# A change to a kernel

A Trainium2 kernel in raw Bass. Each change is traced through the code before it is run; then its result is given, and at the end why.

## The inputs

From the reference program:

~~~python
D_MODEL = 1024
BATCH = 1
SEQ = 256
DEPTH = 1
N_HEADS = 8
HEAD_DIM = 64
ATTN_WIDTH = N_HEADS * HEAD_DIM
ATTN_SCALE = HEAD_DIM ** -0.5
IDX_HEADS = 8
IDX_DIM = 64
IDX_SCALE = (IDX_HEADS ** -0.5) * (IDX_DIM ** -0.5)
TOPK_MAX = 256
Q_BLOCK = 128
CONV_CH = 512
CONV_WIDTH = 31
N_BRANCH = 2
N_BUCKETS = 32
MAX_DISTANCE = 128
N_EXPERTS = 32
TOP_K_EXPERTS = 4
D_EXPERT = 1024
SWIGLU_LIMIT = 7.0
SWIGLU_ALPHA = 1.702
PLE_DIM = 256
LN_EPS = 1e-5
DEEPNORM_ALPHA = (2 * DEPTH) ** 0.25
DEEPNORM_BETA = (8 * DEPTH) ** -0.25
IN_SPLITS = [ATTN_WIDTH, ATTN_WIDTH, ATTN_WIDTH, IDX_HEADS * IDX_DIM, IDX_DIM, IDX_HEADS,
             2 * CONV_CH, D_MODEL, D_MODEL]
IN_COLS = sum(IN_SPLITS)
kernel_name = "hybrid_dsa_conformer_moe_block"
_drawn_inputs = setup_inputs
def setup_inputs(seed: int = 0) -> dict:
    key = jax.random.key(seed)
    ks = jax.random.split(key, 26)
    f32 = jnp.float32
    def nrm(k, shape, fan_in, scale=1.0):
        return jax.random.normal(k, shape, f32) * (scale * fan_in ** -0.5)
    def small(k, shape, s=0.02):
        return jax.random.normal(k, shape, f32) * s
    L = DEPTH
    return {
        "x": jax.random.normal(ks[0], (BATCH, SEQ, D_MODEL), f32),
        "p": jax.random.normal(ks[1], (DEPTH, BATCH, SEQ, PLE_DIM), f32),
        "w_in": nrm(ks[2], (L, D_MODEL, IN_COLS), D_MODEL),
        "b_in": small(ks[3], (L, IN_COLS)),
        "w_o_attn": nrm(ks[4], (L, ATTN_WIDTH, D_MODEL), ATTN_WIDTH),
        "w_dw": nrm(ks[5], (L, CONV_WIDTH, CONV_CH), CONV_WIDTH),
        "b_dw": small(ks[6], (L, CONV_CH)),
        "conv_ln_g": 1.0 + small(ks[7], (L, CONV_CH)),
        "conv_ln_b": small(ks[8], (L, CONV_CH)),
        "w_o_conv": nrm(ks[9], (L, CONV_CH, D_MODEL), CONV_CH),
        "w_out": nrm(ks[10], (L, D_MODEL, D_MODEL), D_MODEL, DEEPNORM_BETA),
        "ln1_g": 1.0 + small(ks[11], (L, D_MODEL)),
        "ln1_b": small(ks[12], (L, D_MODEL)),
        "w_router": nrm(ks[13], (L, D_MODEL, N_EXPERTS), D_MODEL),
        "b_router": small(ks[14], (L, N_EXPERTS), 0.01),
        "w_gate_up": nrm(ks[15], (L, N_EXPERTS, D_MODEL, 2 * D_EXPERT), D_MODEL),
        "b_gate_up": small(ks[16], (L, N_EXPERTS, 2 * D_EXPERT)),
        "w_down": nrm(ks[17], (L, N_EXPERTS, D_EXPERT, D_MODEL), D_EXPERT, DEEPNORM_BETA),
        "b_down": small(ks[18], (L, N_EXPERTS, D_MODEL)),
        "w_ple_gate": nrm(ks[19], (L, D_MODEL, D_MODEL), D_MODEL),
        "w_ple_proj": nrm(ks[20], (L, PLE_DIM, D_MODEL), PLE_DIM, DEEPNORM_BETA),
        "ln2_g": 1.0 + small(ks[21], (L, D_MODEL)),
        "ln2_b": small(ks[22], (L, D_MODEL)),
        "rel_bias": small(ks[23], (N_BUCKETS, N_HEADS), 0.5),
    }
def setup_inputs(seed=0):
    import zlib
    import numpy as np
    out = dict(_drawn_inputs(seed))
    spreads = {}
    factors = {'b_dw': 3.281,
     'conv_ln_g': 4.217,
     'conv_ln_b': 4.547,
     'b_router': 3.382,
     'b_gate_up': 8.0,
     'b_down': 6.627,
     'ln2_g': 2.748,
     'ln2_b': 2.828}
    for name, (base, spread) in spreads.items():
        noise = np.random.default_rng([zlib.crc32(name.encode()), seed]).standard_normal(out[name].shape)
        drawn = base * np.exp(spread * noise) if base else spread * noise
        out[name] = __import__('jax').numpy.asarray(drawn.astype(out[name].dtype))
    for name, factor in factors.items():
        out[name] = (out[name] * factor).astype(out[name].dtype)
    return out
~~~

## The kernel

This version passes the check below. Parts that the changes do not touch are left out, as marked.

~~~python
import concourse.bass as bass
from concourse import mybir
from contextlib import ExitStack
import math
import numpy as np
D, S, P = 1024, 256, 128
NT = S // P
KD = D // P
H, HD = 8, 64
TOPK = min(256, S // 4)
IDX_SCALE = (8 ** -0.5) * (64 ** -0.5)
CW, CC = 31, 512
TAPS = 6
assert (CW - 1) % TAPS == 0
NB = 32
NE, TOPE = 32, 4
PD = 256
CAP = 64
WIDE = 2 * CAP
LIMIT, SW_ALPHA = 7.0, 1.702
EPS = 1e-5
ALPHA = 2 ** 0.25
NEG = -1.0e30
BELOW = -3.0e38
TAKEN = -3.4e38
NOT_THERE = 3.4e38
NMORE = (S - WIDE) // CAP
MORE = NMORE * NE
LIST = NT * P * TOPE // CAP
RANK = 3 * NE + LIST + 1
Q0, K0, V0, QI0 = 0, 512, 1024, 1536
KI0, WI0, CA0, CG0, GA0, GC0, IN_COLS = 2048, 2112, 2120, 2632, 3144, 4168, 5192
NS = 12
ES = 11
SLOT = 2048
PAIR = 2 * SLOT
FRONT = ([("in", QI0, 256), ("in", QI0 + 256, 256), ("in", KI0, 72)]
# ... lines 38 to 43 left out
NF = len(FRONT)
CPE = 6
TILES = ["qi"] * 4 + ["q"] * 4 + ["k"] * 4 + ["a", "a", "g", "g"] * 2 + ["ga"] * 8 + ["gc"] * 8
def rel_bucket_onehot():
    dist = (S - 1) - np.arange(S + P)
    d = np.maximum(dist, 1).astype(np.float32)
    large = 16 + (np.log(d / np.float32(16)) / np.float32(math.log(128 / 16)) * np.float32(16)).astype(np.int32)
    bucket = np.where(dist < 16, dist, np.minimum(large, NB - 1))
    return ((bucket[None, :] == np.arange(NB)[:, None]) & (dist >= 0)[None, :]).astype(np.float32)
def further_passes():
    return np.stack([np.repeat(WIDE + CAP * np.arange(NMORE), NE), np.tile(np.arange(NE), NMORE)], axis=1).astype(np.float32)
class Tally:
    def __init__(self, start=0):
        self.n = start
    def up(self, k=1):
        self.n += k
        return self.n
def program(nc, x, xT, pT, w_in, bT, bki, b_in, w_oa, w_oc, w_out, dwT, convT, ln1T, ln1g, ln1b, w_r, b_r,
            w_gu, bguT, w_dn, b_dn, w_pg, w_pp, ln2g, ln2b, relb, onehot, passes, out, table):
    F32, I32 = mybir.dt.float32, mybir.dt.int32
    ALU, ACT, AX = mybir.AluOpType, mybir.ActivationFunctionType, mybir.AxisListType
    ctx = ExitStack()
    with ctx:
        def sb(name, shape, dt=F32):
            return ctx.enter_context(nc.sbuf_tensor(name, shape, dt))
        def sem(name):
            return ctx.enter_context(nc.semaphore(name))
        ring = sb("ring", [P, NS, SLOT])
        arena = sb("arena", [P, 31575])
        bank = [ctx.enter_context(nc.psum_tensor(f"bank{i}", [P, 512], F32)) for i in range(8)]
        def view(at, n):
            return arena[:, at:at + n]
        x1 = view(0, 2048).rearrange("p (t d) -> p t d", t=NT)
        x_sb = x1
        SC = 2048
        U = CW - 1 + S
# ... lines 80 to 92 left out
        XT = view(SC, 1024).rearrange("p (k q c) -> p k q c", k=KD, q=2)
# ... lines 94 to 102 left out
        EX = 8192
# ... lines 104 to 110 left out
        def wiT_at(t):
            return wiT[:, t * P:(t + 1) * P]
# ... lines 113 to 123 left out
        NC = P // H
# ... lines 125 to 128 left out
        ident, upper, ones = view(o, P), view(o + 2 * P, P), view(o + 3 * P, P)
# ... lines 130 to 146 left out
        NEP = NE + 2
# ... lines 148 to 159 left out
        stats4 = view(o + 1895, 48).rearrange("p (t a b) -> p t a b", t=NT, a=4)
        assert o + 1943 + 512 <= 31575
        relb_sb = sb("relb_sb", [NB, H])
        wr_sb = sb("wr_sb", [P, KD, NE])
        sel = sb("sel", [P, 4 * CAP])[:, :].rearrange("p (t q c) -> p t q c", t=NT, q=2)
        ln1_col = sb("ln1_col", [P, 2 * KD])
        route_sum = sb("route_sum", [P, 2 * NE])
        route_bias = view(EX + 20224, KD * NE).rearrange("p (k e) -> p k e", k=KD)
        picked = sb("picked", [P, NT, NE])
        more = sb("more", [1, LIST + 1], I32)
        wide = sb("wide", [1, NE], I32)
        total = [[bank[2 * t + n] for n in range(2)] for t in range(NT)]
        gate_sum, up_sum, gate_turned, up_turned = bank[4], bank[5], bank[6], bank[7]
        e_in = [sem(f"expert_slot{i}_in") for i in range(ES)]
        more_out = sem("more_out")
        arrived = [sem(f"slot{i}_arrived") for i in range(NS)]
        chunk_used = sem("chunk_used")
        small_in, late_in = sem("small_in"), sem("late_in")
        xT_in, x_in = [sem(f"xT_in{i}") for i in range(4)], sem("x_in")
        first_in = [sem(f"first_in{i}") for i in range(4)]
        warm_ready, no_index = sem("warm_ready"), sem("no_index")
        relb_in, relb_copied = sem("relb_in"), sem("relb_copied")
        tab_out, bias_in, ln_in = sem("tab_out"), sem("bias_in"), sem("ln_in")
        bias_masked = sem("bias_masked")
        consts = sem("consts")
        pool_chain = sem("pool_chain")
        v_chain = sem("v_chain")
        tile_done, tile_out = sem("tile_done"), sem("tile_out")
        wi_done, wi_out, ki_out, wiT_out = sem("wi_done"), sem("wi_out"), sem("ki_out"), sem("wiT_out")
        dots_done, relu_out, relu_used = sem("dots_done"), sem("relu_out"), sem("relu_used")
        score_masked = sem("score_masked")
# ... lines 191 to 233 left out
        def wslot(i):
            return ring[:, i % NS, :]
        def w_view(i):
            what, _, n = FRONT[i]
            kt = 4 if what in ("oa", "oc") else KD
            return wslot(i)[:, 0:kt * n].rearrange("p (k c) -> p k c", k=kt)
        src = {"in": w_in, "oa": w_oa, "oc": w_oc, "out": w_out}
        def wait_chunk(eng, i):
            eng.wait_ge(arrived[i % NS], 16 * (i // NS + (i % NS > 0)))
        def front_used(i):
            what, c0, n = FRONT[i]
            if c0 == KI0:
                return wi_done, 1
            if c0 in (V0, V0 + 256) and what == "in":
                return v_done, 2 + 2 * (c0 > V0)
            if what == "in":
                return tile_done, 2 * sum(w == "in" and b != KI0 and not V0 <= b < QI0 for w, b, _ in FRONT[:i + 1])
            if what == "out":
                return mix_done, 2 + c0 // 256
            return y_done, 4 * (i - FRONT.index(("oa", 0, 512)) + 1)
        PP_E = NE - 4
        PP = PP_E * CPE
        NG = NE * CPE + 1
        NMP = NG + 2
        slots, turn_of, slot_no, last_in, filled = list(range(ES)), [0] * ES, [], [], []
        for n in range(NMP + CPE):
            i = slots.pop(0)
            last_in.append(max([m for m in range(n) if slot_no[m] == i], default=-1))
            turn_of[i] += 1
            slot_no.append(i)
            filled.append(16 * turn_of[i])
            if n != PP:
                slots.append(i)
        def slot_of(n):
            i = slot_no[n]
            if i >= NS // 2:
                return extra[i - NS // 2]
            i = 2 * (((NF + 1) // 2 + i) % (NS // 2))
            return ring[:, i:i + 2, :].rearrange("p a d -> p (a d)")
        def load_no(e, c):
            return e * CPE + c + (1 if e >= PP_E else 0)
        def pair_source(e, c):
            if c < 4:
                return w_gu[bass.ds(e, 1), c * 256:(c + 1) * 256, :].rearrange("e (p r) d -> p (e r d)", r=2)
            return w_dn[bass.ds(e, 1), (c - 4) * 512:(c - 3) * 512, :].rearrange("e (p r) d -> p (e r d)", r=4)
        def load_pair(sp, n, e, c):
            sp.dma_start(slot_of(n), pair_source(e, c)).then_inc(e_in[slot_no[n]], 16)
        def pair_read(n):
            e, c = divmod(n - (1 if n > PP else 0), CPE)
            if c == 3:
                return gu_done, 2 * e + 2
            if c == CPE - 1:
                return d_done, 3 * e + 2
            return chunk_used, e * (CPE - 2) + (c + 1 if c < 4 else c)
        lng2, lnb2 = slot_of(NG - 2)[:, 0:D], slot_of(NG - 2)[:, D:2 * D]
        wpp = slot_of(PP)[:, 0:2 * D].rearrange("p (k d) -> p k d", k=2)
        pple = slot_of(PP)[:, 2 * D:4 * D].rearrange("p (t d) -> p t d", t=NT)
        h_sb = slot_of(NG - 1)[:, 0:2 * D].rearrange("p (t d) -> p t d", t=NT)
        hT = slot_of(NG - 1)[:, 2 * D:4 * D].rearrange("p (k t) -> p k t", k=KD)
        x1_rows = x1.rearrange("p t (c m r) -> p t c r m", c=4, r=2)
        h_rows = h_sb.rearrange("p t (c m r) -> p t c r m", c=2, r=4)
        def pg_view(k, j):
            return slot_of(NG + k // 4)[:, (k % 4) * D + j * 256:(k % 4) * D + (j + 1) * 256]
        def mix_bank(t, j):
            if t == 0:
                return bank[4 + j // 2][:, (j % 2) * 256:(j % 2) * 256 + 256]
            return bank[(6, 7, 2, 3)[j]][:, 0:256]
        def turn_bank(t, j):
            return bank[((0, 1, 4, 5), (4, 5, 4, 5))[t][j]]
        def gate_bank(t, j):
            return bank[4 * t + j][:, 0:256]
        def gather(pe, b=4, ks=range(KD)):
            for k in ks:
                for t in range(NT):
                    mm = pe.matmul(bank[b + k // 4][:, (k % 4) * P:(k % 4 + 1) * P], x1_rows[:, t, k // 2, k % 2, :],
                                   sel[:, t, :, :], start=(t == 0), stop=(t == NT - 1))
                if k % 4 == 3:
                    mm.then_inc(gath_done, 1)
        def first_gather(pe, t, ks):
            for k in ks:
                if t == 1 and k % 4 == 0:
                    pe.wait_ge(x1_ready, 3 + k // 4)
                mm = pe.matmul(bank[2 - 2 * t + k // 4][:, (k % 4) * P:(k % 4 + 1) * P], x1_rows[:, t, k // 2, k % 2, :],
                               sel[:, t, :, :], start=True, stop=True)
                if k % 4 == 3:
                    mm.then_inc((gath_first, gath_done)[t], 1)
        def turn_gates(pe, of):
            for t in range(NT):
                mm = pe.transpose(up_turned[:, t * P:(t + 1) * P], of[:, t].rearrange("p h c -> p (h c)"), ident)
            return mm
        def product(pe, to, rows, w, first, last):
            for half in range(2):
                mm = pe.matmul(to[half * CAP:(half + 1) * CAP, :], rows, w[:, half * 512:(half + 1) * 512],
                               start=first, stop=last)
            return mm
        def turn(pe, rows, to):
            blocks = rows.rearrange("p (m r) -> p r m", r=4)
            for j in range(4):
                mm = pe.transpose(to[:, j * P:(j + 1) * P], blocks[:, j, :], ident)
            return mm
        def down_rows(a, i, r):
            at = r * P + i * CAP
            return a[:, at:at + CAP]
        def combine(pe, q, first=False, last=False, done=None):
            for t in range(NT):
                for n in range(2):
                    a = n * CAP
                    mm = pe.matmul(total[t][n][:, :], G2[a:a + CAP, q, t * P:(t + 1) * P], ysb[a:a + CAP, :],
                                   start=first, stop=last)
                    if done is not None:
                        mm.then_inc(done, 1)
            return mm
        def bias_of(e, g, f, n):
            at = g * 8 + f
            return bgu[:, bass.ds(e, 1), at:at + n].rearrange("p e f -> p (e f)").unsqueeze(2).to_broadcast([P, n, CAP])
        def by_bias(a, n):
            return a.rearrange("p (f c) -> p f c", f=n)
        def swiglu(v, e, b, of_gate, of_up, to, two, n=None):
# ... lines 352 to 360 left out
            for j in range(2):
# ... lines 362 to 369 left out
                else:
                    i.then_inc(selb_ready, 3)
                    v.wait_ge(selb_ready, (e if n is None else n) * 3 + 3)
                nc.vector.tensor_scalar(up[:, at], up[:, at], LIMIT, -LIMIT, ALU.min, ALU.max
                                        ).then_inc(sw_step, 1 if j else 1 + skip)
                v.wait_ge(sw_step, r * 6 + 3 + 2 * j)
                v.wait_ge(sig_in, r + 1)
# ... lines 377 to 381 left out
        def sigmoid(a, e, b, two):
            r = e * 2 + b
            a.wait_ge(sig_in, r + 1)
            a.activation(sg, gt, ACT.Sigmoid, scale=SW_ALPHA).then_inc(sig_out, 1 if two else 2)
        def one_hot(v, first):
            nc.vector.tensor_tensor(sel[:, :, :, :],
                                    iota_c[:, 0:CAP].unsqueeze(1).unsqueeze(1).to_broadcast([P, NT, 2, CAP]),
                                    slot1[:, :, bass.ds(first, 2)].unsqueeze(3).to_broadcast([P, NT, 2, CAP]),
                                    ALU.is_equal).then_inc(sel_ready, 1)
        def first_one_hot(v, t, done):
            nc.vector.tensor_tensor(sel[:, t, :, :], iota_c[:, 0:CAP].unsqueeze(1).to_broadcast([P, 2, CAP]),
                                    slot1[:, t, 0:2].unsqueeze(2).to_broadcast([P, 2, CAP]),
                                    ALU.is_equal).then_inc(done, 1)
        def gates_by_slot(v, first, n0):
            v.wait_ge(sel_ready, n0)
            for q in range(2):
                for t in range(NT):
                    nc.vector.tensor_tensor(
                        selg[:, q, t, :, :], sel[:, t, q:q + 1, :].to_broadcast([P, 2, CAP]),
                        gate[:, t, bass.ds(first + q, 1)].unsqueeze(2).to_broadcast([P, 2, CAP]),
                        ALU.mult).then_inc(selg_ready if (q, t) == (1, 1) else selg_part, 1)
        def select(v, first, n0):
            one_hot(v, first)
            gates_by_slot(v, first, n0)
        def select_second(v, e, q):
# ... lines 407 to 413 left out
            for t in range(NT):
                nc.vector.tensor_tensor(
                    selg[:, q, t, :, :], sel_b[:, t, :].unsqueeze(1).to_broadcast([P, 2, CAP]),
                    gate[:, t, bass.ds(e, 1)].unsqueeze(2).to_broadcast([P, 2, CAP]),
                    ALU.mult).then_inc(selg_part if t == 0 else selb_ready, 1)
        def xt_out(a, n, b0=4):
            for b in range(2):
                a.wait_ge(gath_done, (n - 1) * 2 + (b + 1))
                a.activation(XT[:, 4 * b:4 * b + 4, :, :], bank[b0 + b][:, :].rearrange("p (k q c) -> p k q c", k=4, q=2),
                             ACT.Identity).then_inc(xt_half if b == 0 else xt_ready, 1)
        def read_flag(eng, flag, e):
            if e == 1:
                eng.wait_ge(more_out, 1)
            eng.reg_load(flag, wide[0:1, e:e + 1] if e < NE else more[0:1, LIST:LIST + 1])
        with nc.Block() as block:
            @block.sync
            def _(sp):
# ... lines 431 to 442 left out
                def early(n):
                    load_pair(sp, n, n // CPE, n % CPE)
                def into_ring(n):
                    for i in (NF + 2 * n - NS + 1, NF + 2 * n - NS + 2):
                        sp.wait_ge(*front_used(i if i < NF else i - NS))
                    early(n)
                into_ring(0)
# ... lines 450 to 467 left out
                for n in range(ES, NG):
                    sp.wait_ge(*pair_read(last_in[n]))
                    if n == PP:
                        sp.dma_start(wpp, w_pp.rearrange("(k p) d -> p k d", p=P)).then_inc(e_in[slot_no[n]], 16)
                    else:
                        load_pair(sp, n, *divmod(n - (1 if n > PP else 0), CPE))
                for m in range(2):
                    n = NG + m
                    sp.wait_ge(*pair_read(last_in[n]))
                    sp.dma_start(slot_of(n), w_pg[m * 512:(m + 1) * 512, :].rearrange("(p r) d -> p (r d)", r=4)
                                 ).then_inc(e_in[slot_no[n]], 16)
                sp.wait_ge(*pair_read(NG - 2))
                sp.dma_start(lng2, ln2g.partition_broadcast(P)).then_inc(ln_in, 16)
# ... lines 481 to 495 left out
            def _(g):
                n = Tally()
                g.memset(ident, 0.0).then_inc(pool_chain, 1)
                g.memset(upper, 1.0).then_inc(pool_chain, 1)
                g.memset(u_sb[:, :, 0:CW - 1], 0.0).then_inc(consts, 1)
# ... lines 501 to 505 left out
                g.iota(iota_c, [[1, WIDE]], base=1, channel_multiplier=0,
                       allow_small_or_imprecise_dtypes=True).then_inc(consts, 1)
                g.iota(iota_e, [[1, NE]], base=0, channel_multiplier=0,
                       allow_small_or_imprecise_dtypes=True).then_inc(consts, 1)
                g.wait_ge(pool_chain, 2)
                g.affine_select(out=ident, in_=ident, compare_op=ALU.not_equal, fill=1.0, base=0,
# ... lines 512 to 533 left out
            def _(pe):
                tiles = Tally()
                def two(i, lo=0):
                    wait_chunk(pe, i)
                    for j in range(2):
                        n = tiles.n
                        if n >= 4:
                            pe.wait_ge(tile_out, n - 3)
                        w = w_view(i)
                        for k in range(KD):
                            mm = pe.matmul(bank[n % 4][:, lo:S], w[:, k, j * P:(j + 1) * P], xT_sb[:, k, lo:S],
                                           start=(k == 0), stop=(k == KD - 1))
                        mm.then_inc(tile_done, 1)
                        tiles.up()
# ... lines 548 to 561 left out
                pe.wait_ge(relb_copied, 1)
                pe.matmul(bank[7][:, 0:S + P], relb_copies, oneh_sb[:, :], start=True, stop=True).then_inc(tab_done, 1)
                two(1, TOPK)
                wait_chunk(pe, 2)
# ... lines 566 to 579 left out
                def dots(g):
# ... lines 581 to 588 left out
                    for h in (g, g + 1):
                        a = (h % 2) * 64
                        pe.matmul(bank[4 + h % 4][:, P:3 * P], qiT[a:a + 64, h // 2, P:S], kiT[a:a + 64, 0:S],
                                  start=True, stop=True).then_inc(dots_done, 1)
                dots(0)
                dots(2)
# ... lines 595 to 609 left out
                for g in range(0, H, 2):
# ... lines 611 to 618 left out
                    for h in (g, g + 1):
                        a = (h % 2) * 64
                        pe.matmul(bank[4 + h % 4][:, P:3 * P], qT[a:a + 64, h // 2, P:S], kT[a:a + 64, h // 2, :],
                                  start=True, stop=True).then_inc(lg_done, 1)
                for i in range(10, 17):
                    two(i)
                def turn_probs(h):
                    if h >= 2:
                        pe.wait_ge(pt_out, h - 1)
                    for j, at in enumerate((0, P, 2 * P)):
                        mm = pe.transpose(bank[4 + h % 2][:, j * P:(j + 1) * P], logit[:, h, at:at + P], ident)
                    mm.then_inc(pt_done, 1)
                def times_values(g):
                    pe.wait_ge(pt_out, g + 2)
                    for lo, t, first, last in ((0, 0, True, True), (P, 0, True, False), (S, 1, False, True)):
                        for h in (g, g + 1):
                            a, to = (h % 2) * 64, slice(min(lo, P), min(lo, P) + P)
                            mm = pe.matmul(bank[6][a:a + 64, to], v_sb[:, t, h * 64:h * 64 + 64],
                                           pT_h[:, h % 2, lo:lo + P], start=first, stop=last)
                            if lo == S:
                                mm.then_inc(pv_done, 1)
                pe.wait_ge(sums_ready, 2)
                pe.wait_ge(lg_out, 8)
                pe.matmul(bank[7][:, 0:2 * NE], ones, route_sum[:, :], start=True, stop=True).then_inc(sums_done, 1)
                pe.wait_ge(probs_ready, 2)
                for g in range(0, H, 2):
# ... lines 645 to 650 left out
                    if g == 4:
                        pe.wait_ge(conv_y, 1)
                        pe.matmul(bank[7][:, 0:S], ones, ch_sum, start=True, stop=True).then_inc(mean_done, 1)
                pe.wait_ge(sq_ready, 1)
                pe.wait_ge(mean_out, 1)
                pe.matmul(bank[7][:, 0:S], ones, ch_sum, start=True, stop=True).then_inc(var_done, 1)
                pe.wait_ge(attn_out, 4)
                pe.wait_ge(tile_out, 36)
                def project(i0, rhs, n0):
                    for c in range(8):
                        i = i0 + c // 4
                        if c % 4 == 0:
                            wait_chunk(pe, i)
                        n = n0 + c
                        if n >= 4:
                            pe.wait_ge(y_out, n - 3)
                        for k in range(4):
                            mm = pe.matmul(bank[n % 4][:, 0:S], w_view(i)[:, k, (c % 4) * P:(c % 4 + 1) * P],
                                           rhs[:, k, :], start=(k == 0), stop=(k == 3))
                        mm.then_inc(y_done, 1)
# ... lines 671 to 673 left out
                def mix(t, j, ks=range(KD)):
                    for k in ks:
                        if t == 0 and k == 0:
                            wait_chunk(pe, 25 + j)
                        if t == 0 and j == 0:
                            pe.wait_ge(merged_ready, k + 1)
                        mm = pe.matmul(mix_bank(t, j), merged[:, k, t * P:(t + 1) * P], w_view(25 + j)[:, k, :],
                                       start=(k == 0), stop=(k == KD - 1))
                    if k == KD - 1 and (t == 1 or j == 3):
                        mm.then_inc(mix_done, 1)
                def turn_res(t, j):
                    pe.wait_ge(res_ready, 4 * t + j + 1)
                    if t == 1:
                        pe.wait_ge(rt_out, 3 + j)
                    for k in range(2):
                        mm = pe.transpose(turn_bank(t, j)[:, k * P:(k + 1) * P],
                                          res[:, t, (2 * j + k) * P:(2 * j + k + 1) * P], ident)
                    mm.then_inc(rt_done, 1)
                def route(t, ks):
                    for k in ks:
                        if k % 2 == 0:
                            pe.wait_ge(rt_out, 4 * t + k // 2 + 1)
                        mm = pe.matmul(bank[t][:, 0:NE], resT[:, k, t * P:(t + 1) * P], wr_sb[:, k, :],
                                       start=(k == 0), stop=(k == KD - 1))
                    if k == KD - 1:
                        mm.then_inc(rl_done, 1)
# ... lines 700 to 712 left out
                pe.wait_ge(mask_ready, 1)
                pe.matmul(bank[6][:, 0:NE], upper, mask[:, 0, 0:NE], start=True, stop=True).then_inc(cum_done, 1)
                mix(1, 3, range(4, KD))
                def keep_clock(n):
                    for _ in range(n):
                        pe.matmul(bank[0][:, 0:S], ident, resT[:, 0, :], start=True, stop=True)
# ... lines 719 to 726 left out
                pe.wait_ge(mask_ready, 2)
                pe.matmul(bank[6][:, NE:2 * NE], upper, mask[:, 1, 0:NE], start=False, stop=True).then_inc(cum_done, 1)
                for t in range(NT):
                    pe.matmul(bank[4][0:1, 0:NE], ones[:, 0:1], mask[:, t, 0:NE], start=(t == 0), stop=(t == NT - 1))
# ... lines 731 to 744 left out
                def rank_further():
                    pe.matmul(bank[6][0:MORE, RANK:RANK + 1], upper[0:MORE, 0:MORE], need, start=True, stop=True
                              ).then_inc(rank_done, 1)
                def first_gates(done):
                    pe.wait_ge(selg_ready, 1)
                    turn_gates(pe, selg[:, 0]).then_inc(sgt_done, done)
                top = nc.cur_bb
                def list_further():
                    pe.wait_ge(more_ready, 2)
                    pe.matmul(bank[6][0:1, 3 * NE:3 * NE + LIST], expert_no, place, start=True, stop=True)
                    pe.matmul(bank[6][0:1, 3 * NE + LIST:3 * NE + LIST + 1], need, ones[0:MORE, 0:1], start=True,
                              stop=True).then_inc(list_done, 1)
                def pair(n):
                    pe.wait_ge(e_in[slot_no[n]], filled[n])
                    return slot_of(n)
                def use_gate_up(e, q, weights, wait_xt=False):
                    def part(k, g, w):
                        return product(pe, (gate_sum, up_sum)[g], XT[:, k, q, :], w[:, g * 1024:(g + 1) * 1024],
                                       k == 0, k == KD - 1)
                    for k in range(KD - 2):
                        if k % 2 == 0:
                            w = weights(k // 2)
                        if wait_xt and k == 2:
                            first_gather(pe, 1, range(4, KD))
                            rank_further()
                        if wait_xt and k % 4 == 0:
                            pe.wait_ge((xt_half, xt_ready)[k // 4], 1)
                        if wait_xt and k == 4:
                            first_gates(3)
                        at = slice(k % 2 * SLOT, (k % 2 + 1) * SLOT)
                        part(k, 0, w[:, at])
                        mm = part(k, 1, w[:, at])
                        if k % 2 == 1:
                            mm.then_inc(chunk_used, 1)
                    if wait_xt:
                        list_further()
                        pe.wait_ge(g2_out, 3)
                        turn_bias(up_turned)
                    w = weights(3)
                    for g in range(2):
                        part(KD - 2, g, w[:, 0:SLOT])
                        part(KD - 1, g, w[:, SLOT:PAIR]).then_inc(gu_done, 1)
                def use_gate_up_twice(e, q, weights):
                    for k in range(KD):
                        if k % 2 == 0:
                            pair_w = weights(k // 2)
                        w = pair_w[:, k % 2 * SLOT:(k % 2 + 1) * SLOT]
                        for g, to in enumerate((gate_turned, up_turned)):
                            product(pe, to, XT_b[:, k, :], w[:, g * 1024:(g + 1) * 1024], k == 0, k == KD - 1)
                        for g, to in enumerate((gate_sum, up_sum)):
                            mm = product(pe, to, XT[:, k, q, :], w[:, g * 1024:(g + 1) * 1024], k == 0, k == KD - 1)
                            if k == KD - 1:
                                mm.then_inc(gu_done, 1)
                        if k in (1, 3, 5):
                            mm.then_inc(chunk_used, 1)
                def use_down(e, weights):
                    pe.wait_ge(sig_in, e * 2 + 2)
                    for i in range(2):
                        w = weights(4 + i)
                        for r in range(4):
                            if i == 0 and r % 2 == 0:
                                pe.wait_ge(act_ready, e * 4 + (1 + r // 2))
                            mm = product(pe, gate_turned, down_rows(act, i, r), w[:, r * 1024:(r + 1) * 1024],
                                         (i, r) == (0, 0), (i, r) == (1, 3))
                        if i == 0:
                            mm.then_inc(chunk_used, 1)
                    mm.then_inc(d_done, 3)
                def use_down_twice(e, weights):
                    if e % 2 == 1 and e < NE - 1:
                        pe.wait_ge(xt_ready, e // 2 + 2)
                    pe.wait_ge(act_ready, 4 * e + 2)
                    for i in range(2):
# ... lines 817 to 827 left out
                        if i == 0:
                            mm.then_inc(chunk_used, 1)
                def rows_of(e, q, last=False, done=None):
                    pe.wait_ge(rows_out, e * 2 + 2)
                    combine(pe, q, last=last, done=done)
                def next_gather(e):
                    pe.wait_ge(sel_ready, e // 2 + 2)
                    gather(pe)
                def before(e):
                    if e == 0:
                        pe.wait_ge(bias_rows, 32)
                        pe.wait_ge(bias_ready, 1)
                        combine(pe, 1, first=True)
                    else:
                        rows_of(e - 1, 1 - e % 2)
                def turn_bias(to):
                    pe.wait_ge(bias_gates, 1)
                    for t in range(NT):
                        mm = pe.transpose(to[:, t * P:(t + 1) * P], gate_rows[:, t, :], ident)
                    mm.then_inc(bias_turned, 1)
                def embed(e):
                    t = (e - PP_E) // 2
                    if t == 0:
                        pe.wait_ge(ple_in, 16)
                        pair(PP)
                    for j, to in enumerate((gate_sum, up_sum)):
                        for k in range(2):
                            mm = pe.matmul(to[:, :], pT_sb[:, k, t * P:(t + 1) * P], wpp[:, k, j * 512:(j + 1) * 512],
                                           start=(k == 0), stop=(k == 1))
                        mm.then_inc(pple_done, 1)
                def embedded(e):
                    if e > PP_E and e % 2 == 1:
                        pe.wait_ge(pple_out, 2 * ((e - PP_E) // 2 + 1))
                def one_round(e):
                    q = e % 2
                    weights = lambda c: pair(load_no(e, c))
                    if e:
                        turn_gates(pe, selg[:, q]).then_inc(sgt_done, 3)
                    embedded(e)
                    use_gate_up(e, q, weights, e == 0)
                    for j, (rows, to) in enumerate(((h_gate, gate_turned), (h_up, up_turned))):
                        pe.wait_ge(h_out, 4 * e + 1 + j)
                        if j:
                            pe.wait_ge(g2_out, 3 * e + 3)
                            if e == 0:
                                pe.wait_ge(bias_ready, 1)
                        elif e:
                            pe.wait_ge(rows_out, 2 * e)
                        else:
                            pe.wait_ge(more_out, 1)
                        turn(pe, rows, to).then_inc(t_done, 1 + 2 * j)
                    read_flag(pe, flag, e + 1)
                    before(e)
                    if q == 1 and e < NE - 1:
                        next_gather(e)
                    if e in (PP_E, PP_E + 2):
                        embed(e)
                    use_down(e, weights)
                def two_rounds(e):
                    q = e % 2
                    weights = lambda c: pair(load_no(e, c))
                    if e:
                        turn_gates(pe, selg[:, q]).then_inc(sgt_done, 1)
                    else:
                        first_gather(pe, 1, range(4, KD))
                        first_gates(1)
                    embedded(e)
                    if e == 0:
                        rank_further()
                        list_further()
                        pe.wait_ge(more_out, 1)
                        turn_bias(gate_turned)
                        pe.wait_ge(xt_ready, 1)
                    pe.wait_ge(selb_ready, 3 * e + 1)
                    for k in range(KD):
                        for t in range(NT):
                            mm = pe.matmul(gate_sum[:, k * CAP:(k + 1) * CAP], x1_rows[:, t, k // 2, k % 2, :],
                                           sel_b[:, t, :], start=(t == 0), stop=(t == NT - 1))
                    mm.then_inc(sgt_done, 1)
                    pe.wait_ge(g2_out, 3 * e + 2)
                    if e:
                        pe.wait_ge(rows_out, 2 * e)
                    else:
                        pe.wait_ge(bias_ready, 1)
                    use_gate_up_twice(e, q, weights)
                    read_flag(pe, flag, e + 1)
                    for j, (rows, to) in enumerate(((h_gate, gate_sum), (h_up, up_sum))):
                        pe.wait_ge(h_out, 4 * e + 1 + j)
                        turn(pe, rows, to).then_inc(t_done, 1)
                        if j == 0:
                            before(e)
                    for j, (rows, to) in enumerate(((h_gate, gate_turned), (h_up, up_turned))):
                        pe.wait_ge(h_out, 4 * e + 3 + j)
                        turn(pe, rows, to).then_inc(t_done, 1)
                    pe.wait_ge(t_read, 2 * e + 1)
                    pe.wait_ge(selb_ready, 3 * e + 3)
                    for t in range(NT):
                        mm = pe.transpose(gate_sum[:, t * P:(t + 1) * P],
                                          selg[:, q, t].rearrange("p h c -> p (h c)"), ident)
                    mm.then_inc(sgt_done, 1)
                    if q == 1 and e < NE - 1:
                        pe.wait_ge(g2_out, 3 * e + 3)
                        next_gather(e)
                    use_down_twice(e, weights)
                    pe.wait_ge(rows_out, 2 * e + 1)
                    pe.wait_ge(g2_out, 3 * e + 3)
                    combine(pe, 1 - q).then_inc(d_done, 1)
                    pe.wait_ge(rows_out, 2 * e + 2)
                    if e in (PP_E, PP_E + 2):
                        embed(e)
# ... lines 938 to 976 left out
                with pe.Fori(0, n_more) as r:
                    e = r + NE
                    def weights(c):
                        n = NMP + c
                        pe.wait_ge(e_in[slot_no[n]], r * 16 + filled[n])
                        return slot_of(n)
                    pe.wait_ge(sel_ready, r + (NE // 2 + 1))
# ... lines 984 to 995 left out
                for t in range(NT):
                    for n in range(2):
                        pe.matmul(total[t][n][:, :], ident, gate[:, 0, NE:NE + 1].to_broadcast([P, 512]),
                                  start=False, stop=True).then_inc(comb_done, 1)
                pe.br("pe_last")
                nc.switch_bb("pe_end", parent=top)
            @block.scalar
            def _(a):
# ... lines 1004 to 1022 left out
                def evac(dst, func, bias, scale=1.0, lo=0):
                    n = cnt.n
                    a.wait_ge(tile_done, n + 1)
                    a.activation(dst, bank[n % 4][:, lo:S], func, bias=bias, scale=scale).then_inc(tile_out, 1)
                    cnt.up()
# ... lines 1028 to 1062 left out
                def conv_pair(c):
                    for j in range(2):
                        evac(cy[:, 2 * c + j, :], ACT.Identity, bT_sb[:, 12 + 2 * c + j:13 + 2 * c + j])
                    for j in range(2):
                        evac(cg[:, 2 * c + j, :], ACT.Sigmoid, bT_sb[:, 16 + 2 * c + j:17 + 2 * c + j])
# ... lines 1068 to 1093 left out
                def root(t):
                    a.wait_ge(var1, t + 1)
                    a.activation(rstd[:, t:t + 1], mv[:, t, 1:2], ACT.Sqrt, bias=epsc).then_inc(std1, 1)
                def turned(t, j):
                    a.wait_ge(rt_done, 4 * t + j + 1)
                    a.activation(resT[:, 2 * j:2 * j + 2, t * P:(t + 1) * P],
                                 turn_bank(t, j)[:, 0:2 * P].rearrange("p (k t) -> p k t", k=2), ACT.Identity
                                 ).then_inc(rt_out, 1)
# ... lines 1102 to 1115 left out
                flag = a.alloc_register("act_two_rounds")
                def gates_out(e, q, of, to, skip):
                    a.wait_ge(sgt_done, e * 3 + to)
                    a.activation(G2[:, q, :], of[:, 0:S], ACT.Identity).then_inc(g2_out, 1 + skip)
                def sums_out(e):
                    for j, (rows, of) in enumerate(((h_gate, gate_sum), (h_up, up_sum))):
                        a.wait_ge(gu_done, e * 2 + (1 + j))
                        a.activation(rows, of[:, :], ACT.Identity).then_inc(h_out, 1 + 2 * j)
                def rows_from(of, to):
                    a.activation(ysb, of[:, :], ACT.Identity).then_inc(rows_out, to)
                def next_gathered(e):
                    if e % 2 == 1 and e < NE - 1:
                        xt_out(a, e // 2 + 2)
                def bias_out(of):
                    a.wait_ge(bias_turned, 1)
                    a.activation(G2[:, 1, :], of[:, 0:S], ACT.Identity).then_inc(bias_ready, 1)
                def embedded(e):
                    if e in (PP_E, PP_E + 2):
                        t = (e - PP_E) // 2
                        for j, of in enumerate((gate_sum, up_sum)):
                            a.wait_ge(pple_done, 2 * t + j + 1)
                            a.activation(pple[:, t, j * 512:(j + 1) * 512], of[:, :], ACT.Identity).then_inc(pple_out, 1)
                def one_round(e):
                    gates_out(e, e % 2, up_turned, 3, 2)
                    if e == 0:
                        bias_out(up_turned)
                    sums_out(e)
                    read_flag(a, flag, e + 1)
                    sigmoid(a, e, 0, False)
                    next_gathered(e)
                    embedded(e)
                    a.wait_ge(d_done, 3 * e + 3)
                    rows_from(gate_turned, 2)
                def two_rounds(e):
                    q = e % 2
                    gates_out(e, q, up_turned, 1, 0)
                    if e == 0:
                        bias_out(gate_turned)
                    a.wait_ge(sgt_done, 3 * e + 2)
                    a.activation(XT_b, gate_sum[:, :].rearrange("p (k c) -> p k c", k=KD), ACT.Identity
                                 ).then_inc(g2_out, 1)
                    for j, (rows, of) in enumerate(((h_gate, gate_sum), (h_up, up_sum))):
                        a.wait_ge(gu_done, 2 * e + 1 + j)
                        a.activation(rows, of[:, :], ACT.Identity).then_inc(h_out, 1)
                    read_flag(a, flag, e + 1)
                    for j, (rows, of) in enumerate(((h_gate, gate_turned), (h_up, up_turned))):
                        a.wait_ge(t_done, 4 * e + 1 + j)
                        a.activation(rows, of[:, :], ACT.Identity).then_inc(h_out, 1)
                    sigmoid(a, e, 0, True)
                    gates_out(e, 1 - q, gate_sum, 3, 0)
                    next_gathered(e)
                    sigmoid(a, e, 1, True)
                    a.wait_ge(d_done, 3 * e + 1)
                    rows_from(gate_turned, 1)
                    a.wait_ge(d_done, 3 * e + 3)
                    rows_from(up_sum, 1)
                    embedded(e)
# ... lines 1173 to 1210 left out
            def _(v):
# ... lines 1212 to 1284 left out
                for half in range(2):
# ... lines 1286 to 1303 left out
                    if half == 0:
# ... lines 1305 to 1307 left out
                        for t, (lo, n) in enumerate(((0, P), (P, S))):
                            nc.vector.tensor_tensor(logit[:, :, lo:lo + n], logit[:, :, lo:lo + n],
                                                    ssum[:, t, :].unsqueeze(2).to_broadcast([P, H, n]), ALU.mult
                                                    ).then_inc(probs_ready, 1)
                def sum_channels(of, done):
                    nc.vector.tensor_tensor(ch_pair, of[:, 0:2, :], of[:, 2:4, :], ALU.add).then_inc(v_chain, 1)
                    v.wait_ge(v_chain, c.up())
                    nc.vector.tensor_tensor(ch_sum, ch_pair[:, 0, :], ch_pair[:, 1, :], ALU.add).then_inc(done, 1)
# ... lines 1316 to 1329 left out
                def merge(n):
                    v.wait_ge(y_done, n + 1)
                    b = bank[n % 4][:, 0:S]
                    if n < 8:
                        nc.vector.tensor_tensor(merged[:, n, :], b, sga[:, n, :], ALU.mult).then_inc(y_out, 1)
                    else:
                        m = n - 8
                        nc.vector.tensor_tensor(sgc[:, m, :], b, sgc[:, m, :], ALU.mult).then_inc(y_out, 1)
                        v.wait_ge(y_out, n + 1)
                        nc.vector.tensor_tensor(merged[:, m, :], merged[:, m, :], sgc[:, m, :], ALU.add
                                                ).then_inc(merged_ready, 1)
# ... lines 1341 to 1358 left out
                def residual(t, j):
                    at = slice(j * 256, (j + 1) * 256)
                    v.wait_ge(mix_done, 1 if t == 0 else 2 + j)
                    nc.vector.scalar_tensor_tensor(res[:, t, at], x_sb[:, t, at], ALPHA, mix_bank(t, j),
                                                   ALU.mult, ALU.add).then_inc(res_ready, 1)
                    v.wait_ge(res_ready, 4 * t + j + 1)
                    nc.vector.bn_stats(stats4[:, t, j, :], res[:, t, at]).then_inc(v_chain, 1)
                    c.up()
                def moments(t):
                    v.wait_ge(v_chain, c.n)
                    nc.vector.bn_aggr(mv[:, t, :], stats4[:, t, :, :]).then_inc(var1, 1)
                    v.wait_ge(var1, t + 1)
                    v.wait_ge(ln_in, 32)
                def scale(t, j):
                    at = slice(j * 512, (j + 1) * 512)
                    nc.vector.scalar_tensor_tensor(x1[:, t, at], res[:, t, at], mv[:, t, 0:1], lng1[:, at],
                                                   ALU.subtract, ALU.mult).then_inc(v_chain, 1)
                    c.up()
                def one_over(t):
                    v.wait_ge(std1, t + 1)
                    nc.vector.reciprocal(rstd[:, t:t + 1], rstd[:, t:t + 1]).then_inc(v_chain, 1)
                    v.wait_ge(v_chain, c.up())
                def shift(t, j):
                    at = slice(j * 512, (j + 1) * 512)
                    v.wait_ge(v_chain, c.n)
                    nc.vector.scalar_tensor_tensor(x1[:, t, at], x1[:, t, at], rstd[:, t:t + 1], lnb1[:, at],
                                                   ALU.mult, ALU.add).then_inc(x1_ready, 1)
# ... lines 1386 to 1401 left out
                def late_shift(t):
                    nc.vector.tensor_scalar(rl[:, t, :], rl[:, t, :], top8[:, t, 0:1], None, ALU.subtract
                                            ).then_inc(rl_shift, 1)
# ... lines 1405 to 1417 left out
                def slots(t):
                    nc.vector.scalar_tensor_tensor(slot1[:, t, 0:NE], bank[6][:, t * NE:(t + 1) * NE], 1.0,
                                                   mask[:, t, 0:NE], ALU.add, ALU.mult).then_inc(v_chain, 1)
                    v.wait_ge(v_chain, c.up())
# ... lines 1422 to 1472 left out
                def next_pair(e):
                    if e % 2 == 1 and e < NE - 1:
                        v.wait_ge(sgt_done, 3 * e + 3)
                        select(v, e + 1, e // 2 + 2)
                def list_out():
                    v.wait_ge(list_done, 1)
                    nc.vector.tensor_copy(more[:, :], bank[6][0:1, 3 * NE:3 * NE + LIST + 1]).then_inc(more_out, 1)
                def one_round(e):
                    next_pair(e)
                    if e == 0:
                        list_out()
                    read_flag(v, flag, e + 1)
                    swiglu(v, e, 0, gate_turned, up_turned, act, False)
                def two_rounds(e):
                    if e == 0:
                        list_out()
                    select_second(v, e, e % 2)
                    read_flag(v, flag, e + 1)
                    swiglu(v, e, 0, gate_sum, up_sum, act, True)
                    next_pair(e)
                    swiglu(v, e, 1, gate_turned, up_turned, act_b, True)
# ... lines 1494 to 1554 left out
_INS = ["x", "xT", "pT", "w_in", "bT", "bki", "b_in", "w_oa", "w_oc", "w_out", "dwT", "convT", "ln1T", "ln1g", "ln1b", "w_r",
        "b_r", "w_gu", "bguT", "w_dn", "b_dn", "w_pg", "w_pp", "ln2g", "ln2b", "relb", "onehot", "passes"]
def kernel(x, p, w_in, b_in, w_o_attn, w_dw, b_dw, conv_ln_g, conv_ln_b, w_o_conv, w_out, ln1_g, ln1_b,
# ... lines 1558 to 1562 left out
    def rows(a):
        return _np.asarray(a).reshape(-1, P).T
# ... lines 1565 to 1582 left out
    for name in _INS:
        a = _np.ascontiguousarray(given[name])
        arrays[f"in_{name}"] = a
        args.append(nc.dram_tensor(f"in_{name}", a.shape, _mybir.dt.from_np(a.dtype), kind="ExternalInput").ap())
    out = nc.dram_tensor("out_0", (S, D), _mybir.dt.float32, kind="ExternalOutput").ap()
    table = nc.dram_tensor("bias_table", (P, H, S + P), _mybir.dt.float32, kind="Internal").ap()
# ... lines 1589 to 1592 left out
~~~

## The check

Each version is built for the chip and then run in the instruction-level simulator with its race detector on. The run must end, and the outputs must be finite and agree with the reference within bounds. A version can fail by a data race, a semaphore race, a deadlock, NaN or inf, wrong values, a read of memory that it has not written, or a refusal by the build. The simulator fills memory that was never written with NaN and refuses most reads of bytes that still belong to an earlier tile. The race detector takes semaphore waits and drains, with what follows from them, as order. Queue order serves between TensorE's matmuls and transposes, except in the row-tile case below; on another engine it does not order a compute instruction's write after an earlier compute instruction's read, whatever the distance. It also counts as data races, when nothing orders them, two engines on one PSUM bank and 32-partition quadrant, reads included; two matmuls from different row tiles of one tiling mode into one bank and quadrant; and two Pool instructions in which different Q7 cores both read or both write the same 16 partitions, the cores being counted from each operand's start partition. A wait on an engine's compute instruction covers its earlier compute instructions. Most reads of SBUF or PSUM bytes last written under another tensor's name are refused, padding included.

## Change 1, to the kernel above

~~~diff
--- before.py
+++ after.py
@@ -255,11 +255,12 @@
         PP = PP_E * CPE
         NG = NE * CPE + 1
         NMP = NG + 2
+        LAST = NE * CPE - 2
         slots, turn_of, slot_no, last_in, filled = list(range(ES)), [0] * ES, [], [], []
         for n in range(NMP + CPE):
             i = slots.pop(0)
             last_in.append(max([m for m in range(n) if slot_no[m] == i], default=-1))
-            turn_of[i] += 1
+            turn_of[i] += 2 if n == LAST else 1
             slot_no.append(i)
             filled.append(16 * turn_of[i])
             if n != PP:
@@ -277,6 +278,13 @@
                 return w_gu[bass.ds(e, 1), c * 256:(c + 1) * 256, :].rearrange("e (p r) d -> p (e r d)", r=2)
             return w_dn[bass.ds(e, 1), (c - 4) * 512:(c - 3) * 512, :].rearrange("e (p r) d -> p (e r d)", r=4)
         def load_pair(sp, n, e, c):
+            if n == LAST:
+                to = slot_of(n).rearrange("p (r d) -> p r d", r=2)
+                of = w_gu[bass.ds(e, 1), c * 256:(c + 1) * 256, :].rearrange("e (p r) d -> p (e r) d", r=2)
+                for g in range(2):
+                    sp.dma_start(to[:, :, g * 1024:(g + 1) * 1024], of[:, :, g * 1024:(g + 1) * 1024]
+                                 ).then_inc(e_in[slot_no[n]], 16)
+                return
             sp.dma_start(slot_of(n), pair_source(e, c)).then_inc(e_in[slot_no[n]], 16)
         def pair_read(n):
             e, c = divmod(n - (1 if n > PP else 0), CPE)
@@ -757,7 +765,7 @@
                 def pair(n):
                     pe.wait_ge(e_in[slot_no[n]], filled[n])
                     return slot_of(n)
-                def use_gate_up(e, q, weights, wait_xt=False):
+                def use_gate_up(e, q, weights, wait_xt=False, halved=False):
                     def part(k, g, w):
                         return product(pe, (gate_sum, up_sum)[g], XT[:, k, q, :], w[:, g * 1024:(g + 1) * 1024],
                                        k == 0, k == KD - 1)
@@ -780,8 +788,10 @@
                         list_further()
                         pe.wait_ge(g2_out, 3)
                         turn_bias(up_turned)
-                    w = weights(3)
+                    w = slot_of(LAST) if halved else weights(3)
                     for g in range(2):
+                        if halved:
+                            pe.wait_ge(e_in[slot_no[LAST]], filled[LAST] - 16 * (1 - g))
                         part(KD - 2, g, w[:, 0:SLOT])
                         part(KD - 1, g, w[:, SLOT:PAIR]).then_inc(gu_done, 1)
                 def use_gate_up_twice(e, q, weights):
@@ -864,7 +874,7 @@
                     if e:
                         turn_gates(pe, selg[:, q]).then_inc(sgt_done, 3)
                     embedded(e)
-                    use_gate_up(e, q, weights, e == 0)
+                    use_gate_up(e, q, weights, e == 0, e == NE - 1)
                     for j, (rows, to) in enumerate(((h_gate, gate_turned), (h_up, up_turned))):
                         pe.wait_ge(h_out, 4 * e + 1 + j)
                         if j:
@@ -883,6 +893,9 @@
                     if e in (PP_E, PP_E + 2):
                         embed(e)
                     use_down(e, weights)
+                def keep_busy(n):
+                    for _ in range(n):
+                        pe.matmul(up_sum[:, 0:S], ident, x1[:, 0, 0:S], start=True, stop=True)
                 def two_rounds(e):
                     q = e % 2
                     weights = lambda c: pair(load_no(e, c))
@@ -898,12 +911,16 @@
                         pe.wait_ge(more_out, 1)
                         turn_bias(gate_turned)
                         pe.wait_ge(xt_ready, 1)
+                    keep_busy(1)
                     pe.wait_ge(selb_ready, 3 * e + 1)
                     for k in range(KD):
+                        if k % 2:
+                            keep_busy(1)
                         for t in range(NT):
                             mm = pe.matmul(gate_sum[:, k * CAP:(k + 1) * CAP], x1_rows[:, t, k // 2, k % 2, :],
                                            sel_b[:, t, :], start=(t == 0), stop=(t == NT - 1))
                     mm.then_inc(sgt_done, 1)
+                    keep_busy(2)
                     pe.wait_ge(g2_out, 3 * e + 2)
                     if e:
                         pe.wait_ge(rows_out, 2 * e)
~~~

### Trace

1. Hunks in order.
   - Slot table: adds `LAST = NE * CPE - 2`; `turn_of[i]` grows by 2 at that load, so `filled` grows by 32 there.
   - `load_pair`: load `LAST` becomes two DMAs, each adding 16 to `e_in[slot_no[LAST]]`.
   - `use_gate_up`: new argument `halved`; the last chunk waits per half, at `filled[LAST] - 16 * (1 - g)`.
   - `one_round`: passes `e == NE - 1`; `keep_busy` is defined after it and writes `up_sum` (bank 5), columns 0:256.
   - `two_rounds`: 1 + 4 + 2 `keep_busy` matmuls around the `sel_b` gather.

2. Which load is `LAST`? NE = 32 and CPE = 6 give LAST = 190. `PP_E` = 28 and `PP` = 168. `load_no(31, 3)` = 186 + 3 + 1 = 190. It is therefore the last gate/up chunk of the last expert, which is the chunk `weights(3)` would give at e = 31. In `for n in range(ES, NG)`, `divmod(189, 6)` = (31, 3), which agrees.

3. Slot arithmetic. Up to load 168 the slot is n % 11. Load 168 takes slot 3 and does not give it back, leaving the queue 4..10, 0, 1, 2. Load 169 takes slot 4, and load 190 is 21 places later in a cycle of 10, so it takes slot 5. Slot 5's loads are 5, 16, ..., 159 (15 of them), then 170, 180 and 190. After load 180 its turn is 17, a value of 272. Load 190 raises it to 19, so `filled[190]` = 304. The half waits are 288 for g = 0 and 304 for g = 1.

4. Do later users of slot 5 keep matching? Load 200 (`NMP + 5`, with NMP = 195) takes slot 5 again with turn 20, so `filled` = 320. The further passes wait for `r * 16 + filled[n]`, and this base contains the extra 16. Their load number is not 190, so `load_pair` takes its old single DMA there. The totals agree.

5. Is the slot free when the two DMAs start? `last_in[190]` = 180. `pair_read(180)` gives `divmod(179, 6)` = (29, 5), so the wait is `d_done` at 89. It stands before `load_pair` and covers both DMAs, since both are issued from the same queue after it. Slot 5 is below `NS // 2` = 6, so it lies in `ring`, under the same tensor name as before.

6. Shapes and halves. `to` is [P, 2, 2048] and `of` is [P, 2, 2048] from 256 rows of `w_gu`. For g the DMA moves `[:, :, g * 1024:(g + 1) * 1024]`, which are slot columns g*1024.. and 2048 + g*1024... `part(KD - 2, g, w[:, 0:SLOT])` reads columns g*1024.. of the first 2048, and `part(KD - 1, ...)` reads the same range of the second 2048. Each half of the product reads exactly one DMA's bytes. Partitions stay in dim 0 on the SBUF side and the inner runs are 4 KiB, so the operands are legal.

7. Does the g = 0 wait prove that the first DMA has landed? The two `sp.dma_start` calls run in `for g in range(2)` with no wait between them, and both add to `e_in[5]`. Before them the value is 272. The PE waits for 288, then reads the g = 0 columns.
   - By the Trainium skill's page on DMA, a DMA's increment of 16 consists of separate +1 writes, one per participating engine, and these engines finish independently. It states that with two DMAs in flight on one semaphore, a wait for the first one's total can pass before that DMA has landed, because the second one's early completions fill the count.
   - Here 288 = 272 + 16 can be reached as 12 increments from the first DMA and 4 from the second. Both spread over 128 partitions on up to 16 engines. Being issued on the same queue does not make all of the first DMA's increments land before any of the second's; the same page says completion is not FIFO per issuing engine.
   - Nothing else stands between. The PE's only wait for the g = 0 columns is the 288 line, since `w = slot_of(LAST) if halved` skips `pair`. The suspicion holds: different increments can meet this wait. The wait for 304 is the full total of both DMAs and is sound.

8. When is that wait reached? In `one_round(31)`, through `halved`. The build issues both DMAs for every input, because load 190 is issued unconditionally in the SP loop. Whether expert 31 takes `one_round` or `two_rounds` depends on its flag. In `two_rounds`, `weights(3)` calls `pair(190)`, which waits for the full 304. An expert with more than 64 rows takes the wide path. With 256 tokens and 4 of 32 experts each, the mean is 32 rows per expert, so the one-round path is the likely one for expert 31.

9. Contrast with the existing waits: `ln_in` is waited for at 32 and `bias_rows` at 32, totals that leave no mix open. Groups needing earlier pieces have their own semaphores (`xT_in`, `first_in`, four each). So step 7's partial wait on a shared semaphore is new among the printed lines.

10. `keep_busy` operands: `ident` is [128, 128] as stationary, `x1[:, 0, 0:S]` is [128, 256] as moving, and the output is 256 fp32 columns of bank 5. The sizes fit one bank. `x1` has been complete since its shift steps and already feeds the gathers.

11. Does `keep_busy` disturb open groups? The gather accumulates in `gate_sum`, bank 4. `start=True` on bank 5 clears flags only in bank 5. The next real use of bank 5, in `use_gate_up_twice`, opens with `k == 0` as start, so it overwrites the filler. TensorE's order covers those writes.

12. Can a reader of bank 5 still be active at the first `keep_busy`, which stands before `pe.wait_ge(rows_out, 2 * e)`?
    - After a `two_rounds(e - 1)`, ScalarE's `rows_from(up_sum, 1)` is closed by that round's `pe.wait_ge(rows_out, 2 * e + 2)`.
    - After a `one_round(e - 1)`, `sums_out` is closed by the `h_out` waits, and `embed`'s copies are closed by `embedded(e)` on `pple_out`.
    - For e = 0, `pe.wait_ge(xt_ready, 1)` stands before it.
    - After an odd `one_round`, `xt_out` reads bank 5. The printed lines show no `xt_ready` wait on PE between that and the next round. The rest of `swiglu` and lines 938 to 976 are left out, so this remains undecided; the original gather into bank 4 at that point needs a like order.

13. Weighing. The slot totals, halves, shapes and slot release all close. The partial wait of step 7 is a definite fault: a count of 288 on `e_in[5]` is met by increments of either of two unordered DMAs. A stale read of the g = 0 weights would be its consequence, but the ambiguous wait is met first. The bank 5 question of step 12 is only possible and lies on the less common path. The forecast is a semaphore race at the `filled[LAST] - 16` wait.

Verdict before the run: it fails with a semaphore race (chance of passing: 7 in 100).

### Result

The version failed with a semaphore race.

~~~text
SemaphoreRace: PE (I-4179) waits for semaphore $105 expert_slot5_in >= 288, which can be met by SP (I-491) (incremented it to 288) and also by SP (I-492) (incremented it to 304): on hardware the wait may pass after either.
~~~

## Trying a fix

Step 7 found this. I-491 and I-492 are the g = 0 and g = 1 DMAs of load 190; each adds 16 to `expert_slot5_in`, so PE's wait for 288 has two candidates. The gate half needs its own semaphore, which `pair` must also await for `two_rounds`.

~~~diff
--- before.py
+++ after.py
@@ -173,4 +173,5 @@
         e_in = [sem(f"expert_slot{i}_in") for i in range(ES)]
         more_out = sem("more_out")
+        last_gate_in = sem("last_gate_in")
         arrived = [sem(f"slot{i}_arrived") for i in range(NS)]
         chunk_used = sem("chunk_used")
@@ -261,5 +262,5 @@
             i = slots.pop(0)
             last_in.append(max([m for m in range(n) if slot_no[m] == i], default=-1))
-            turn_of[i] += 2 if n == LAST else 1
+            turn_of[i] += 1
             slot_no.append(i)
             filled.append(16 * turn_of[i])
@@ -284,5 +285,5 @@
                 for g in range(2):
                     sp.dma_start(to[:, :, g * 1024:(g + 1) * 1024], of[:, :, g * 1024:(g + 1) * 1024]
-                                 ).then_inc(e_in[slot_no[n]], 16)
+                                 ).then_inc(e_in[slot_no[n]] if g else last_gate_in, 16)
                 return
             sp.dma_start(slot_of(n), pair_source(e, c)).then_inc(e_in[slot_no[n]], 16)
@@ -764,4 +765,6 @@
                               stop=True).then_inc(list_done, 1)
                 def pair(n):
+                    if n == LAST:
+                        pe.wait_ge(last_gate_in, 16)
                     pe.wait_ge(e_in[slot_no[n]], filled[n])
                     return slot_of(n)
@@ -792,5 +795,5 @@
                     for g in range(2):
                         if halved:
-                            pe.wait_ge(e_in[slot_no[LAST]], filled[LAST] - 16 * (1 - g))
+                            pe.wait_ge(e_in[slot_no[LAST]] if g else last_gate_in, filled[LAST] if g else 16)
                         part(KD - 2, g, w[:, 0:SLOT])
                         part(KD - 1, g, w[:, SLOT:PAIR]).then_inc(gu_done, 1)
~~~

Each half now has one candidate increment: `last_gate_in` reaches 16 only by g = 0, and `expert_slot5_in` goes from 272 to 288 only by g = 1. Load 200 returns to 304, after `gu_done` 64, which follows both waits. Both round forms await both halves. Remaining risks are one more semaphore and the bank 5 fillers: `one_round` reads `XT` with no printed later wait, so a left-out `xt_ready` wait likely precedes each round and covers them. Chance of passing: 86 in 100.

The patched version passed the check.

The run confirms that each half's wait now has one source. The patch cures the fault without added order: the gate half can still start alone in `one_round`, and `pair(190)` awaits both halves, as the change did. The forecast's claim that load 200 follows `gu_done` 64, and its likely `xt_ready` wait, rest on left-out lines. No run tested `keep_busy` alone, the printed lines show no other split load to mend, and the patched version was not run on a chip.

## Why change 1 failed

The deciding rule is in the check's message and in the Trainium skill's DMA page: a DMA's 16 is made of separate increments from engines that finish independently, so a partial total of two DMAs in flight names neither. Before the change each load was one DMA, waited for at its full total.

A chip can be harmed: by that page such a wait can pass early, so g = 0 could multiply by whatever load 180 left in the slot. Stale values were not run.

The trace in hindsight. Step 7 decided it, on the arithmetic of step 3, which holds when recounted. Step 8's row limit for the wide path and its likely route for expert 31 were guesses; the lines that choose the path are left out. Step 9 called 32 a total of `ln_in`, but the `lng2` load adds to it as well. That load waits for `pair_read(NG - 2)`, which comes after the printed wait for 32 in `moments`, so it opens no mix there; the loads that make up the 32 are in left-out lines. Step 12 left open whether `keep_busy` can meet `xt_out` on bank 5. The patched version keeps `keep_busy` unchanged and the check raised nothing there; for a chip, and for mixed paths not run, that stays open.

To carry over. When one load is split into several DMAs so that a consumer can start on the first part, check that each part waited for separately has its own semaphore, or that the later DMA is issued only after a wait has covered the earlier one's full increment. While both are in flight, a partial total on a shared semaphore does not say which part landed, and issue order alone does not help.
